# A change to a kernel

A Trainium2 kernel in raw Bass. Each change is traced through the code before it is run; then its result is given, and at the end why.

## The inputs

From the reference program:

~~~python
D_MODEL = 1024
BATCH = 1
SEQ = 1024
DEPTH = 1
CHUNK = 64
Q_BLOCK = 2 * CHUNK
N_META = 16
HEAD_DIM = 64
MIX_WIDTH = D_MODEL
ATTN_WIDTH = MIX_WIDTH // 2
CONV_WIDTH = MIX_WIDTH - ATTN_WIDTH
N_ATTN_HEADS = ATTN_WIDTH // HEAD_DIM
N_MIX_GROUPS = MIX_WIDTH // HEAD_DIM
CONV_K = 3
SPLIT_SIZES = (ATTN_WIDTH, ATTN_WIDTH, ATTN_WIDTH, N_ATTN_HEADS, CONV_WIDTH, CONV_WIDTH, CONV_WIDTH)
IN_WIDTH = sum(SPLIT_SIZES)
N_GROUPS = 4
EXPERTS_PER_GROUP = 8
N_EXPERTS = N_GROUPS * EXPERTS_PER_GROUP
TOP_K = 2
D_EXPERT = D_MODEL // 2
MOE_BLOCK = 128
EPS = 1e-6
kernel_name = "hymba_fox_shortconv_hmoe_block"
_drawn_inputs = setup_inputs
def setup_inputs(seed: int = 0) -> dict:
    key = jax.random.key(seed)
    ks = jax.random.split(key, 20)
    f32 = jnp.float32
    nrm = lambda k, shape, scale: jax.random.normal(k, shape, f32) * scale
    return {
        'x': nrm(ks[0], (BATCH, SEQ, D_MODEL), 1.0),
        'meta_tokens': nrm(ks[1], (N_META, D_MODEL), 1.0),
        'attn_norm': 1.0 + nrm(ks[2], (DEPTH, D_MODEL), 0.02),
        'w_in': nrm(ks[3], (DEPTH, D_MODEL, IN_WIDTH), D_MODEL ** -0.5),
        'b_forget': jax.random.uniform(ks[4], (DEPTH, N_ATTN_HEADS), f32, 1.0, 4.0),
        'conv_w': nrm(ks[5], (DEPTH, CONV_K, CONV_WIDTH), CONV_K ** -0.5),
        'mix_norm': 1.0 + nrm(ks[6], (DEPTH, MIX_WIDTH), 0.02),
        'w_out': nrm(ks[7], (DEPTH, MIX_WIDTH, D_MODEL), MIX_WIDTH ** -0.5),
        'ffn_norm': 1.0 + nrm(ks[8], (DEPTH, D_MODEL), 0.02),
        'w_router_group': nrm(ks[9], (DEPTH, D_MODEL, N_GROUPS), D_MODEL ** -0.5),
        'b_router_group': nrm(ks[10], (DEPTH, N_GROUPS), 0.01),
        'w_router_expert': nrm(ks[11], (DEPTH, D_MODEL, N_EXPERTS), D_MODEL ** -0.5),
        'b_router_expert': nrm(ks[12], (DEPTH, N_EXPERTS), 0.01),
        'w_gate': nrm(ks[13], (DEPTH, N_EXPERTS, D_MODEL, D_EXPERT), D_MODEL ** -0.5),
        'w_up': nrm(ks[14], (DEPTH, N_EXPERTS, D_MODEL, D_EXPERT), D_MODEL ** -0.5),
        'w_down': nrm(ks[15], (DEPTH, N_EXPERTS, D_EXPERT, D_MODEL), D_EXPERT ** -0.5),
        'final_norm': 1.0 + nrm(ks[16], (D_MODEL,), 0.02),
    }
def setup_inputs(seed=0):
    import zlib
    import numpy as np
    out = dict(_drawn_inputs(seed))
    spreads = {}
    factors = {'ffn_norm': 3.03, 'b_router_group': 6.559, 'b_router_expert': 6.368, 'final_norm': 2.858}
    for name, (base, spread) in spreads.items():
        noise = np.random.default_rng([zlib.crc32(name.encode()), seed]).standard_normal(out[name].shape)
        drawn = base * np.exp(spread * noise) if base else spread * noise
        out[name] = __import__('jax').numpy.asarray(drawn.astype(out[name].dtype))
    for name, factor in factors.items():
        out[name] = (out[name] * factor).astype(out[name].dtype)
    return out
~~~

## The kernel

This version passes the check below. Parts that the changes do not touch are left out, as marked.

~~~python
import concourse.bass as bass
from concourse import mybir
from contextlib import ExitStack, contextmanager
F32 = mybir.dt.float32
F32R = mybir.dt.float32r
BF16 = mybir.dt.bfloat16
I32 = mybir.dt.int32
U32 = mybir.dt.uint32
ACT = mybir.ActivationFunctionType
ALU = mybir.AluOpType
AX = mybir.AxisListType
P = 128
SEQ, META, D = 1024, 16, 1024
L = SEQ + META
NT = SEQ // P
KD = D // P
# ... lines 17 to 20 left out
NG, EPG, NE, DE = 4, 8, 32, 512
# ... lines 22 to 24 left out
BLK = 96
OVB = 2 * SEQ // BLK // 2 * 2 + 2
NBLK = NE + OVB
UNITS, UNIT = 6, 2048
NB_LESS = SEQ // BLK
BANK = 512
CH = 348
LP = 3 * CH
CHUNKS = [(b * CH, CH) for b in range(3)]
class Chain:
    def __init__(self, eng, sem):
        self.eng, self.sem, self.base, self.n, self.off = eng, sem, 0, 0, None
    def link(self, ins):
        ins.then_inc(self.sem, 1)
        self.n += 1
        self.eng.wait_ge(self.sem, self.base + self.n if self.off is None else self.off + (self.base + self.n))
    def enter(self, i, per):
        self.base, self.n, self.off, self.per = self.base + self.n, 0, i * per, per
    def leave(self, trips):
        assert self.n == self.per, (self.n, self.per)
        self.base, self.n, self.off = self.base + trips * self.per, 0, None
def wait_apart(eng, sem, value, passed):
# ... lines 47 to 58 stand in the diff
            self.sem = lambda name: used.append(named(name)) or used[-1]
            yield
            self.sem = named
            with self.nc.Block() as block:
                @block.gpsimd
                def _(pool):
                    for sem in used:
                        pool.sem_clear(sem)
    def sb(self, ctx, name, shape, dt):
        return ctx.enter_context(self.nc.sbuf_tensor(name, shape, dt))
    def ps(self, ctx, name, shape, dt=F32):
        return ctx.enter_context(self.nc.psum_tensor(name, shape, dt))
def constants(c, nc, mix_norm):
    made = c.sem("const_made")
    load = c.sem("const_load")
    steps = [
        (c.ident, 0.0), (c.maskneg, 0.0), (c.blkavg, 0.0), (c.tri, 1.0), (c.ones_bf, 1.0), (c.ident_bf, 0.0)]
    with nc.Block() as block:
        @block.sync
        def _(sp):
            for j in range(KD):
                sp.dma_start(c.mixg[:, j:j + 1], mix_norm[0, j * P:(j + 1) * P].rearrange("(p o) -> p o", o=1)).then_inc(load, 16)
            sp.wait_ge(load, 16 * KD)
        @block.gpsimd
        def _(pool):
            for buf, value in steps:
                nc.gpsimd.memset(buf[:], value).then_inc(made, 1)
            pool.wait_ge(made, len(steps))
            nc.gpsimd.affine_select(out=c.ident[:], in_=c.ident[:], compare_op=ALU.not_equal, fill=1.0, base=0,
                                    pattern=[[-1, P]], channel_multiplier=1)
            nc.gpsimd.affine_select(out=c.ident_bf[:], in_=c.ident_bf[:], compare_op=ALU.not_equal, fill=1.0, base=0,
                                    pattern=[[-1, P]], channel_multiplier=1)
            nc.gpsimd.affine_select(out=c.maskneg[:], in_=c.maskneg[:], compare_op=ALU.is_ge, fill=NEG, base=0,
                                    pattern=[[-1, P]], channel_multiplier=1)
            nc.gpsimd.affine_select(out=c.tri[:], in_=c.tri[:], compare_op=ALU.is_gt, fill=0.0, base=0,
                                    pattern=[[1, P]], channel_multiplier=-1).then_inc(made, 1)
        @block.vector
        def _(dve):
            dve.wait_ge(made, len(steps))
            nc.vector.memset(c.blkavg[0:HD, 0:HD], 1.0 / HD)
            nc.vector.memset(c.blkavg[HD:P, HD:P], 1.0 / HD)
            nc.vector.memset(c.eps[:], EPS)
def norm_and_transpose(c, nc, x, meta_tokens, attn_norm):
    with ExitStack() as ctx:
        xt = [c.sb(ctx, f"n_x{s}", [P, D], F32) for s in range(2)]
        zt = [c.sb(ctx, f"n_z{s}", [P, D], F32) for s in range(2)]
        gain = c.sb(ctx, "n_gain", [P, D], F32)
# ... lines 106 to 109 left out
        gain_in = c.sem("n_gain_in")
        x_in = [c.sem(f"n_x_in{s}") for s in range(2)]
        squared, scaled, turned, hi_done, lo_done = (c.sem("n_" + n) for n in
                                                     ("squared", "scaled", "turned", "hi_done", "lo_done"))
        own_a, passed = c.sem("n_own_a"), c.sem("n_passed")
        ROUNDS = NT // 2
        with nc.Block() as block:
            @block.sync
            def _(sp):
                sp.dma_start(xt[1][0:META, :], meta_tokens[:, :]).then_inc(x_in[1], 16)
                sp.dma_start(xt[0][:], x[0, 0:P, :]).then_inc(x_in[0], 16)
                sp.dma_start(gain[:], attn_norm[0, :].partition_broadcast(P)).then_inc(gain_in, 16)
                def load(i, u):
                    sp.wait_ge(scaled, i * 2 + (1 + u))
                    sp.dma_start(xt[u % 2][:], x[0, bass.ds(i * (2 * P) + u * P, P), :]).then_inc(x_in[u % 2], 16)
                load(0, 1)
                with sp.Fori(0, ROUNDS - 1) as i:
                    for u in range(2, 4):
                        load(i, u)
            @block.scalar
            def _(act):
# ... lines 131 to 133 left out
                def root(slot, m, arrived, before):
                    act.wait_ge(x_in[slot], arrived)
                    if before is not None:
                        act.wait_ge(turned, before)
# ... lines 138 to 144 left out
                def high(slot, n, m, col):
                    wait_apart(act, turned, n, passed)
# ... lines 147 to 164 left out
            def _(dve):
# ... lines 166 to 170 left out
                def low(slot, n, m, col):
                    dve.wait_ge(hi_done, n)
                    nc.vector.tensor_tensor(c.zl[:, :, bass.ds(col, m)],
                                            pz[slot][:].rearrange("p (k t) -> p k t", t=P)[:, :, 0:m],
                                            c.zh[:, :, bass.ds(col, m)].bitcast(F32), ALU.subtract).then_inc(lo_done, 1)
# ... lines 176 to 195 left out
            def _(pe):
                def turn(slot, n, m):
                    pe.wait_ge(scaled, n)
                    for k in range(KD):
                        last = nc.tensor.transpose(pz[slot][:, k * P:k * P + m], zt[slot][0:m, k * P:(k + 1) * P],
                                                   c.ident[0:m, 0:m])
                    last.then_inc(turned, 1)
                pe.sem_inc(turned, 1)
                turn(1, 2, META)
                with pe.Fori(0, ROUNDS) as i:
                    for u in range(2):
                        pe.wait_ge(lo_done, i * 2 + (1 + u))
                        turn(u, i * 2 + (3 + u), P)
# ... lines 209 to 217 left out
        for out, (at, n) in zip(outs, cols):
# ... lines 219 to 229 left out
def mixers(c, nc, w_in, b_forget, conv_w):
    GR = [tile_groups(i) for i in range(NT)] * 2
    STEPS = 2 * NT
    before = [sum(len(g) for g in GR[:s]) for s in range(STEPS + 1)]
    NGR = before[-1]
    NPV = STEPS // 2
    TAPS = 3
# ... lines 237 to 242 left out
    with ExitStack() as ctx:
        raw = [c.sb(ctx, f"a_raw{s}", [P, KD, P], F32) for s in range(2)]
# ... lines 245 to 267 left out
        F = {n: c.sem("f_" + n) for n in ("w_in", "w_hi", "w_lo", "multiplied", "y_done", "mag_done", "exp_done",
# ... lines 269 to 277 left out
        S = {n: c.sem("a_" + n) for n in names}
        raw_in = [c.sem(f"a_raw_in{s}") for s in range(2)]
# ... lines 280 to 294 left out
        with nc.Block() as block:
            @block.sync
            def _(sp):
                def load(i, t):
                    sp.wait_ge(S["split_lo"], i * WT + (t + 1))
                    col = (Q0, K0, V0, X0, C0, B0, Q0 + P, K0 + P)[t]
                    sp.dma_start(raw[t % 2][:], w_in[0, :, bass.ds(i * P + col, P)].rearrange("(k p) n -> p k n", p=P)
                                 ).then_inc(raw_in[t % 2], 16)
                sp.dma_start(f_w[:], w_in[0, :, F0:F0 + HEADS].rearrange("(k p) n -> p k n", p=P)).then_inc(F["w_in"], 16)
                sp.dma_start(f_bias[:], b_forget[0, :].rearrange("(p o) -> p o", o=1)).then_inc(F["w_in"], 16)
                for t in range(2):
                    load(0, t)
                for t in range(TAPS):
                    for f in range(FT):
                        sp.dma_start(taps[:, t * FT + f:t * FT + f + 1],
                                     conv_w[0, t, f * P:(f + 1) * P].rearrange("(p o) -> p o", o=1)).then_inc(S["taps_in"], 16)
# ... lines 311 to 326 left out
            def _(act):
                nc.scalar.preload_act_table_set(LN_AND_EXP)
                def split_high(i, t):
                    act.wait_ge(raw_in[t % 2], i * (16 * WT // 2) + 16 * (t // 2 + 1))
                    act.wait_ge(S["projected"], i * WT + (t + 1))
                    nc.scalar.activation(wh[t % 2][:], raw[t % 2][:], ACT.Copy).then_inc(S["split_hi"], 1)
                act.wait_ge(F["w_in"], 32)
# ... lines 334 to 342 left out
                with act.Fori(0, PAIRS) as i:
# ... lines 344 to 354 left out
                    nc.scalar.activation(qs[upper, 1, :], pj[upper, 0:SEQ], ACT.Copy, scale=HD ** -0.5).then_inc(S["q_hi"], 1)
# ... lines 356 to 374 left out
                    for s in range(STEPS + 2):
# ... lines 376 to 388 left out
                        if 1 <= s <= STEPS:
# ... lines 390 to 392 left out
                            for a, group in enumerate(GR[r]):
                                n = before[r] + a
                                act.wait_ge(S["turned"], i * NGR + (n + 1))
# ... lines 396 to 409 left out
                        if s == STEPS - 1:
                            act.wait_ge(S["gated"], i + 1)
                            nc.scalar.activation(u[:, 0:SEQ], cv[:, 0:SEQ], ACT.Square).then_inc(S["c_squared"], 1)
                            split(NEXT + 1)
                        if s == STEPS:
                            act.wait_ge(S["c_averaged"], i + 1)
                            nc.scalar.activation(u[:, 0:SEQ], s3[:, 0:SEQ], ACT.Ln, bias=c.eps[:, 0:1]).then_inc(S["c_ln"], 1)
                            act.wait_ge(S["c_ln"], i + 1)
                            nc.scalar.activation(u[:, 0:SEQ], u[:, 0:SEQ], ACT.Exp, scale=-0.5).then_inc(S["c_rooted"], 1)
                    act.wait_ge(S["o_scaled"], i + 1)
                    nc.scalar.activation(tp[0][:, 0:SEQ], o[:, 0:SEQ], ACT.Square).then_inc(S["squared"], 1)
                    act.wait_ge(S["averaged"], i + 1)
                    nc.scalar.activation(tp[1][:, 0:SEQ], s3[:, 0:SEQ], ACT.Ln, bias=c.eps[:, 0:1]).then_inc(S["o_ln"], 1)
                    act.wait_ge(S["o_ln"], i + 1)
                    nc.scalar.activation(tp[1][:, 0:SEQ], tp[1][:, 0:SEQ], ACT.Exp, scale=-0.5).then_inc(S["rooted"], 1)
            @block.vector
            def _(dve):
# ... lines 427 to 453 left out
                with dve.Fori(0, PAIRS) as i:
# ... lines 455 to 482 left out
                    for s in range(STEPS + 2):
                        if s >= 2 and s <= STEPS:
                            dve.wait_ge(S["turned"], i * NGR + before[s - 1])
                            if s % 2 == 0:
                                nc.vector.tensor_copy(meta_probs[:], tp[0][:, 0:META]).then_inc(S["meta_kept"], 1)
                        if s < STEPS:
# ... lines 489 to 494 left out
                            dve.sem_inc(S["passed"], 1)
# ... lines 496 to 530 left out
                        if s in (10, 11, 12):
                            t = s - 10
                            src = u[:, META - (TAPS - 1) + t:META - (TAPS - 1) + t + SEQ]
# ... lines 534 to 542 left out
                        if s == STEPS - 2:
                            dve.wait_ge(S["projected"], i * WT + 8)
                            nc.vector.tensor_tensor(cv[:, 0:SEQ], cv[:, 0:SEQ], pj[:, 0:SEQ], ALU.mult).then_inc(S["gated"], 1)
# ... lines 546 to 553 left out
                    def mix(value, root, col):
# ... lines 555 to 561 left out
                    nc.vector.tensor_tensor(o[:, BANK:SEQ], o[:, BANK:SEQ], pt[:], ALU.mult).then_inc(S["o_scaled"], 1)
# ... lines 563 to 565 left out
                    mix(o, tp[1], 0).then_inc(S["mixed"], 1)
                chain.leave(PAIRS)
            @block.tensor
            def _(pe):
# ... lines 570 to 595 left out
                with pe.Fori(0, PAIRS) as i:
# ... lines 597 to 623 left out
                    nc.tensor.transpose(s3[0:META, 2 * BANK:2 * BANK + P], o[:, 0:META], c.ident[:]).then_inc(S["v_turned"], 1)
                    for s in range(STEPS + 2):
# ... lines 626 to 650 left out
                        if 1 <= s <= STEPS:
                            r = s - 1
                            pe.wait_ge(S["probs"], i * STEPS + (r + 1))
                            for a, group in enumerate(GR[r]):
# ... lines 655 to 658 left out
                                for kt in group:
                                    if kt == "meta":
                                        pe.wait_ge(S["meta_kept"], i * NPV + (r + 1) // 2)
                                        for b, probs in enumerate((meta_probs[:], tp[1][:, 0:META])):
                                            mm = nc.tensor.transpose(pt[0:META, at + b * P:at + (b + 1) * P],
                                                                     probs, c.ident[:])
                                    else:
                                        mm = nc.tensor.transpose(pt[:, at:at + P],
                                                                 tp[r % 2][:, META + kt * P:META + (kt + 1) * P],
                                                                 c.ident[:])
                                    at += P
                                mm.then_inc(S["turned"], 1)
# ... lines 671 to 691 left out
def output_projection(c, nc, x, w_out, ffn_norm, w_rg, b_rg, w_re, b_re):
    NR = NG + NE
    SLOTS = 4
    with ExitStack() as ctx:
        raw = [c.sb(ctx, f"o_raw{s}", [P, D], F32) for s in range(SLOTS)]
        wh = c.sb(ctx, "o_wh", [P, KD, D], F32R)
        wl = c.sb(ctx, "o_wl", [P, KD, D], F32R)
        mh = [c.sb(ctx, f"o_mh{s}", [P, KD, P], F32R) for s in range(2)]
        ml = [c.sb(ctx, f"o_ml{s}", [P, KD, P], F32R) for s in range(2)]
        xt = [c.sb(ctx, f"o_x{s}", [P, D], F32) for s in range(2)]
        z2 = [c.sb(ctx, f"o_z2{s}", [P, D], F32) for s in range(2)]
        z2t = [c.sb(ctx, f"o_z2t{s}", [P, D], F32) for s in range(2)]
        gain = c.sb(ctx, "o_gain", [P, D], F32)
        blank = c.sb(ctx, "o_blank", [BLK, D], F32)
        wr = c.sb(ctx, "o_wr", [P, KD, NR], F32)
        br = c.sb(ctx, "o_br", [P, NR], F32)
        ss, ms, rs = (c.sb(ctx, "o_" + n, [P, 2], F32) for n in ("ss", "ms", "rs"))
        ph = [c.ps(ctx, f"o_ph{s}", [P, D]) for s in range(2)]
# ... lines 710 to 720 stand in the diff
            return buf[:].rearrange("p (k t) -> p k t", k=KD)
        ROUNDS = NT // 2
        with nc.Block() as block:
            @block.sync
            def _(sp):
                def weights(k):
                    if k >= SLOTS:
                        sp.wait_ge(S["w_lo"], k - SLOTS + 1)
                    sp.dma_start(raw[k % SLOTS][:], w_out[0, k * P:(k + 1) * P, :]).then_inc(raw_in[k % SLOTS], 16)
                for k in range(SLOTS):
# ... lines 731 to 733 left out
                for k in range(SLOTS, KD):
                    weights(k)
                sp.dma_start(gain[:], ffn_norm[0, :].partition_broadcast(P)).then_inc(small_in, 16)
# ... lines 737 to 740 left out
                def step(i, n, ahead):
# ... lines 742 to 745 left out
                    sp.dma_start(c.z2rows[bass.ds(i * (2 * P) + n * P, P), :], z2[n][:]).then_inc(stored[n], 16)
# ... lines 747 to 754 left out
            def _(pool):
                nc.gpsimd.memset(blank[:], 0.0).then_inc(S["blanked"], 1)
                pool.wait_ge(S["blanked"], 1)
                for b in range(NE, NBLK):
                    pool.wait_ge(S["multiplied"], 2 + 1 + (b - NE) * (NT - 1) // OVB)
                    pool.dma_start(c.yrows[b * BLK:(b + 1) * BLK, :], blank[:]).then_inc(S["blank_out"], 16)
                pool.wait_ge(S["blank_out"], 16 * OVB)
            @block.scalar
            def _(act):
                nc.scalar.preload_act_table_set(LN_AND_EXP)
                chain = Chain(act, S["own_a"])
                def mix_high(i, n):
                    wait_apart(act, S["multiplied"], i * 2 + (n + 1), S["passed"])
                    nc.scalar.activation(mh[n % 2][:], mix_tile(i, n), ACT.Copy).then_inc(S["m_hi"], 1)
                def step(i, n, ahead):
                    act.wait_ge(S["h2_done"], i * 2 + (n + 1))
                    act.wait_ge(stored[n], i * 16 + 16)
                    wait_apart(act, S["turned"], i * 2 + (n + 1), S["passed"])
# ... lines 773 to 778 left out
                    act.wait_ge(S["turned"], i * 2 + (n + 3))
                    act.wait_ge(S["logits"], i * 2 + (n + 1))
                    nc.scalar.activation(z2t[n][:], pz[:], ACT.Copy).then_inc(S["t_copied"], 1)
                for n in range(2):
                    mix_high(0, n)
                for k in range(KD):
                    act.wait_ge(raw_in[k % SLOTS], 16 * (k // SLOTS + 1))
                    nc.scalar.activation(wh[:, k, :], raw[k % SLOTS][:], ACT.Copy).then_inc(S["w_hi"], 1)
# ... lines 787 to 794 left out
            def _(dve):
# ... lines 796 to 801 left out
                def step(i, n, ahead):
# ... lines 803 to 810 left out
                    dve.wait_ge(S["logits"], i * 2 + (n + 3))
                    nc.vector.tensor_tensor(c.logits[:, bass.ds(i * 2 + n, 1), :].rearrange("p o n -> p (o n)"),
                                            pl[:, n * P:n * P + NR], br[:], ALU.add).then_inc(S["logits_out"], 1)
# ... lines 814 to 826 left out
            def _(pe):
                pe.sem_inc(S["multiplied"], 2)
                pe.sem_inc(S["turned"], 2)
                pe.sem_inc(S["logits"], 2)
# ... lines 831 to 834 left out
                def step(i, n, ahead):
# ... lines 836 to 842 left out
                    pe.wait_ge(S["t_copied"], i * 2 + (n + 1))
                    for k in range(KD):
                        mm = nc.tensor.transpose(pz[:, k * P:(k + 1) * P], z2[n][:, k * P:(k + 1) * P], c.ident[:])
                    mm.then_inc(S["turned"], 1)
# ... lines 847 to 850 left out
                    pe.wait_ge(S["t_copied"], i * 2 + (n + 2))
                    pe.wait_ge(S["logits_out"], i * 2 + (n + 1))
# ... lines 853 to 855 left out
                    mm.then_inc(S["logits"], 1)
                pe.sem_inc(S["t_copied"], 1)
                pe.sem_inc(S["logits_out"], 1)
# ... lines 859 to 869 left out
def route(c, nc, w_gate, w_up, w_down):
    with ExitStack() as ctx:
# ... lines 872 to 907 left out
        S = {n: c.sem("r_" + n) for n in ("made", "g_ready", "g_exp", "e_ready", "e_exp", "marked", "counted", "placed",
                                          "collected", "own")}
        tile4 = lambda ap: ap.rearrange("p t (g e) -> p t g e", e=EPG)
        with nc.Block() as block:
            @block.gpsimd
            def _(pool):
                nc.gpsimd.iota(iota_i[:], pattern=[[1, NE]], base=0, channel_multiplier=0)
                nc.gpsimd.iota(limits_i[:], pattern=[[BLK, NB_LESS]], base=BLK, channel_multiplier=0)
                nc.gpsimd.iota(row_i[:], pattern=[[1, BLK]], base=0, channel_multiplier=0)
                nc.gpsimd.iota(block_i[:], pattern=[[1, NBLK + 1]], base=0, channel_multiplier=0)
                nc.gpsimd.iota(lane_i[:], pattern=[[0, 1]], base=0, channel_multiplier=1).then_inc(S["made"], 1)
            @block.sync
            def _(sp):
                for j in range(UNITS):
                    to, src = unit(c.raw[j], j, 0, w_gate, w_up, w_down)
                    sp.dma_start(to, src).then_inc(c.raw_in[j], 16)
            @block.scalar
            def _(act):
                act.wait_ge(S["g_ready"], 1)
                nc.scalar.activation(gd[:], gd[:], ACT.Exp).then_inc(S["g_exp"], 1)
                act.wait_ge(S["e_ready"], 1)
                nc.scalar.activation(eexp[:], ediff[:], ACT.Exp).then_inc(S["e_exp"], 1)
            @block.tensor
            def _(pe):
                pe.wait_ge(S["marked"], 1)
                nc.tensor.matmul(p_in[:, 0:NT * NE], c.tri[:], both[:].rearrange("p t e -> p (t e)"), start=True, stop=True)
                nc.tensor.matmul(p_tot[:, 0:NT * NE], c.ones_bf[:], both[:].rearrange("p t e -> p (t e)"), start=True,
                                 stop=True).then_inc(S["counted"], 1)
                pe.wait_ge(S["placed"], 1)
                for out, values in ((p_lane, token_lane), (p_tile, token_tile)):
                    for n in range(2 * NT):
                        mm = nc.tensor.matmul(out[0:BLK, 0:NBLK + 1], in_row[:, n, :], values[:, n, :], start=n == 0,
                                              stop=n == 2 * NT - 1)
                mm.then_inc(S["collected"], 1)
            @block.vector
            def _(dve):
# ... lines 944 to 1026 left out
                link(V.tensor_copy(lanes[:], p_lane[0:BLK, 0:NBLK + 1]))
                link(V.scalar_tensor_tensor(out=c.row_tokens[:], in0=p_tile[0:BLK, 0:NBLK + 1], scalar=float(P),
                                            in1=lanes[:], op0=ALU.mult, op1=ALU.add))
def unit(raw, j, e, w_gate, w_up, w_down):
    if j < 4:
        n, part = DE, (w_gate, w_up)[j // 2][0, bass.ds(e, 1), (j % 2) * D // 2:(j % 2 + 1) * D // 2, :]
    else:
        n, part = D, w_down[0, bass.ds(e, 1), (j % 2) * DE // 2:(j % 2 + 1) * DE // 2, :]
    return raw[:].rearrange("p (k n) -> p k n", n=n), part.rearrange("o (k p) n -> p (o k) n", p=P)
def experts(c, nc, tag, pairs, block0, w_gate, w_up, w_down):
# ... lines 1037 to 1039 left out
    BY_DVE = [j for j in range(UNITS) if j != ON_POOL]
    ND = len(BY_DVE)
    raw = c.raw
    with ExitStack() as ctx:
        wh = [c.sb(ctx, f"{tag}_wh{s}", [P, UNIT], F32R) for s in range(RING)]
        wl = [c.sb(ctx, f"{tag}_wl{s}", [P, UNIT], F32R) for s in range(RING)]
        xg = [c.sb(ctx, f"{tag}_xg{s}", [BLK, D], F32) for s in range(2)]
        xh = [c.sb(ctx, f"{tag}_xh{s}", [P, KD * BLK], F32R) for s in range(2)]
        xl = [c.sb(ctx, f"{tag}_xl{s}", [P, KD * BLK], F32R) for s in range(2)]
        ids = [c.sb(ctx, f"{tag}_ids{s}", [BLK, 1], I32) for s in range(2)]
        act_g = c.sb(ctx, tag + "_act_g", [BLK, DE], F32)
        hid = c.sb(ctx, tag + "_hid", [BLK, DE], F32)
        hh = c.sb(ctx, tag + "_hh", [P, DE // P * BLK], F32R)
        hl = c.sb(ctx, tag + "_hl", [P, DE // P * BLK], F32R)
        ys = [c.sb(ctx, f"{tag}_ys{s}", [BLK, D], F32) for s in range(2)]
        pg = c.ps(ctx, tag + "_pg", [BLK, BANK])
        pu = c.ps(ctx, tag + "_pu", [BLK, BANK])
        px = c.ps(ctx, tag + "_px", [P, D])
        phid = c.ps(ctx, tag + "_phid", [P, BANK])
        py = c.ps(ctx, tag + "_py", [BLK, D])
        S = {n: c.sem(f"{tag}_{n}") for n in ("w_hi", "lo_dve", "lo_pool", "unit_used", "x_turned", "x_hi", "x_lo",
# ... lines 1061 to 1067 stand in the diff
        def banks4(ap):
            return ap.rearrange("p (b n) -> p b n", n=BANK)[:, :, 0:4 * BLK]
        def rounds(eng, body, last=None):
            if not dynamic:
                body(0, True)
                with eng.Fori(1, pairs) as i:
                    body(i, False)
                if last:
                    last(pairs)
                return
            n = eng.value_load(c.over_expert[0:1, OVB:OVB + 1], min_val=0, max_val=OVB // 2)
# ... lines 1079 to 1089 left out
        def done(N):
            return [N * ND + (ND + 1 + BY_DVE.index(j)) if j != ON_POOL else N + 2 for j in range(UNITS)]
        def products(N, j):
            return N * UNITS + (RING + j + 1)
# ... lines 1094 to 1096 left out
        with nc.Block() as block:
            @block.sync
            def _(sp):
                def load(i, first):
                    for u in range(2):
                        N = i * 2 + u
                        if dynamic:
                            e = sp.value_load(c.over_expert[0:1, bass.ds(N, 1)], min_val=0, max_val=NE - 1)
                        else:
                            e = N
                        if first and u == 0 and not dynamic:
                            continue
                        for j in range(UNITS):
                            sp.wait_ge(lo_sem(j), N * ND + (1 + BY_DVE.index(j)) if j != ON_POOL else N + 1)
                            to, src = unit(raw[j], j, e, w_gate, w_up, w_down)
                            sp.dma_start(to, src).then_inc(raw_in[j], 16)
                rounds(sp, load)
            @block.gpsimd
            def _(pool):
                pool.sem_inc(S["lo_pool"], 1)
                def gather(slot, column, n):
                    nc.gpsimd.tensor_copy(ids[slot][:], c.row_tokens[:, column]).then_inc(S["ids_ready"], 1)
                    wait_apart(pool, S["ids_ready"], n, S["passed"])
                    nc.gpsimd.indirect_dma_start(out=xg[slot][:], out_offset=None, in_=c.z2rows[:, :],
                                                 in_offset=bass.IndirectOffsetOnAxis(ap=ids[slot][:, 0:1], axis=0)
                                                 ).then_inc(gathered[slot], 16)
                def body(i, first):
                    for u in range(2):
                        N = i * 2 + u
                        if first and u == 0:
                            gather(0, slice(block0, block0 + 1), 1)
                        pool.wait_ge(S["x_turned"], N + 1)
                        gather(1 - u, bass.ds(N + (block0 + 1), 1), N + 2)
                        j = ON_POOL
                        s = (UNITS * u + j) % RING
                        pool.wait_ge(S["w_hi"], N * UNITS + (j + 1))
                        nc.gpsimd.tensor_tensor(wl[s][:], raw[j][:], wh[s][:].bitcast(F32),
                                                ALU.subtract).then_inc(S["lo_pool"], 1)
                def last(n):
                    pool.wait_ge(gathered[0], n * 16 + 16)
                rounds(pool, body, last)
            @block.scalar
            def _(act):
                def high(N, u, j):
                    s = (UNITS * u + j) % RING
                    act.wait_ge(raw_in[j], N * 16 + 16)
                    act.wait_ge(S["unit_used"], N * UNITS + (j + 1))
                    nc.scalar.activation(wh[s][:], raw[j][:], ACT.Copy).then_inc(S["w_hi"], 1)
# ... lines 1145 to 1149 left out
                def y_out(i, u, N):
# ... lines 1151 to 1154 left out
                    act.dma_start(c.yrows[bass.ds(N * BLK + block0 * BLK, BLK), :], ys[u][:]).then_inc(stored[u], 16)
# ... lines 1156 to 1174 left out
                def last(n):
                    y_out(n - 1, 1, n * 2 - 1)
                    for u in range(2):
                        wait_apart(act, stored[u], n * 16 + 16, S["passed"])
                rounds(act, body, last)
            @block.vector
            def _(dve):
# ... lines 1182 to 1188 left out
                def low(N, u, j):
                    s = (UNITS * u + j) % RING
                    dve.wait_ge(S["w_hi"], N * UNITS + (j + 1))
                    nc.vector.tensor_tensor(wl[s][:], raw[j][:], wh[s][:].bitcast(F32), ALU.subtract).then_inc(S["lo_dve"], 1)
# ... lines 1193 to 1212 left out
            def _(pe):
# ... lines 1214 to 1216 left out
                def turn_x(k, slot, arrived):
                    pe.wait_ge(gathered[slot], arrived)
# ... lines 1219 to 1223 left out
                def body(i, first):
                    for u in range(2):
# ... lines 1226 to 1231 left out
                        for j in range(4):
                            s = (UNITS * u + j) % RING
                            out = (pg, pu)[j // 2]
                            pe.wait_ge(lo_sem(j), ready[j])
                            for b in range(4):
                                k = (j % 2) * 4 + b
                                n = slice(b * DE, (b + 1) * DE)
                                mm = three_passes(nc, out[:], xh[u][:, k * BLK:(k + 1) * BLK], xl[u][:, k * BLK:(k + 1) * BLK],
                                                  wh[s][:, n], wl[s][:, n], k == 0, k == KD - 1)
# ... lines 1241 to 1250 left out
                        for j in (4, 5):
                            s = (UNITS * u + j) % RING
                            pe.wait_ge(lo_sem(j), ready[j])
                            for b in range(2):
                                k = (j - 4) * 2 + b
                                for half in range(2):
                                    n = slice(b * D + half * BANK, b * D + (half + 1) * BANK)
                                    mm = three_passes(nc, py[:, half * BANK:(half + 1) * BANK], hh[:, k * BLK:(k + 1) * BLK],
                                                      hl[:, k * BLK:(k + 1) * BLK], wh[s][:, n], wl[s][:, n], k == 0, k == 3)
                            mm.then_inc(S["unit_used"], 1)
                rounds(pe, body)
def combine(c, nc, final_norm, out):
    U = 4
    with ExitStack() as ctx:
        ids = [[c.sb(ctx, f"e_ids{u}{j}", [P, 1], I32) for j in range(2)] for u in range(U)]
        y = [[c.sb(ctx, f"e_y{u}{j}", [P, D], F32) for j in range(2)] for u in range(U)]
        acc = [c.sb(ctx, f"e_acc{u}", [P, D], F32) for u in range(U)]
        res = [c.sb(ctx, f"e_res{u}", [P, D], F32) for u in range(U)]
# ... lines 1269 to 1275 stand in the diff
            @block.gpsimd
            def _(pool):
                with pool.Fori(0, NT // U) as i:
                    for u in range(U):
                        pool.wait_ge(S["summed"], i * U + (u + 1))
                        for j in range(2):
                            nc.gpsimd.tensor_copy(ids[u][j][:], c.slot_of[:, bass.ds(i * U + (u + j * NT), 1)]
                                                  ).then_inc(S["ids_ready"], 1)
                            wait_apart(pool, S["ids_ready"], i * (2 * U) + (2 * u + j + 1), S["passed"])
                            nc.gpsimd.indirect_dma_start(out=y[u][j][:], out_offset=None, in_=c.yrows[:, :],
                                                         in_offset=bass.IndirectOffsetOnAxis(ap=ids[u][j][:, 0:1], axis=0)
                                                         ).then_inc(y_in[u][j], 16)
            @block.sync
            def _(sp):
                sp.dma_start(gain[:], final_norm[:].partition_broadcast(P)).then_inc(S["gain_in"], 16)
                with sp.Fori(0, NT // U) as i:
                    for u in range(U):
                        sp.wait_ge(S["done"], i * U + (U + u + 1))
                        sp.dma_start(out[0, bass.ds(i * (U * P) + u * P, P), :], res[u][:]).then_inc(stored[u], 16)
                for u in range(U):
                    sp.wait_ge(stored[u], 16 * (NT // U + 1))
            @block.scalar
            def _(act):
                nc.scalar.preload_act_table_set(LN_AND_EXP)
                chain = Chain(act, S["own_a"])
                with act.Fori(0, NT // U) as i:
                    chain.enter(i, 2 * U)
                    for u in range(U):
                        act.wait_ge(S["summed"], i * U + (U + u + 1))
                        act.wait_ge(stored[u], i * 16 + 16)
                        chain.link(nc.scalar.activation(res[u][:], acc[u][:], ACT.Square, accum_out=ss[:, u:u + 1]))
                        chain.link(nc.scalar.activation(ms[:, u:u + 1], ss[:, u:u + 1], ACT.Ln, scale=1.0 / D,
                                                        bias=c.eps[:, 0:1]))
                        nc.scalar.activation(rs[:, u:u + 1], ms[:, u:u + 1], ACT.Exp, scale=-0.5).then_inc(S["rooted"], 1)
                chain.leave(NT // U)
            @block.vector
            def _(dve):
                chain = Chain(dve, S["own"])
                dve.sem_inc(S["summed"], U)
                dve.sem_inc(S["done"], U)
                for u in range(U):
                    dve.sem_inc(stored[u], 16)
                dve.wait_ge(S["gain_in"], 16)
                def finish(i, u):
                    dve.wait_ge(S["rooted"], i * U + (u + 1))
                    nc.vector.scalar_tensor_tensor(out=res[u][:], in0=acc[u][:], scalar=rs[:, u:u + 1], in1=gain[:],
                                                   op0=ALU.mult, op1=ALU.mult).then_inc(S["done"], 1)
                with dve.Fori(0, NT // U) as i:
                    chain.enter(i, U)
                    for u in range(U):
                        h2 = c.mx[:, :, bass.ds(i * (U * P) + u * P, P)]
                        w = [c.weight[:, bass.ds(i * U + (u + j * NT), 1)] for j in range(2)]
                        for j in range(2):
                            dve.wait_ge(y_in[u][j], i * 16 + 16)
                        dve.wait_ge(S["done"], i * U + (u + 1))
                        chain.link(nc.vector.scalar_tensor_tensor(out=flat(acc[u][:]), in0=flat(y[u][0][:]), scalar=w[0],
                                                                  in1=h2, op0=ALU.mult, op1=ALU.add))
                        nc.vector.scalar_tensor_tensor(out=acc[u][:], in0=y[u][1][:], scalar=w[1], in1=acc[u][:],
                                                       op0=ALU.mult, op1=ALU.add).then_inc(S["summed"], 1)
                        if u >= 1:
                            finish(i, u - 1)
# ... lines 1337 to 1345 stand in the diff
        c.blkavg = c.sb(ctx, "blkavg", [P, P], F32)
        c.tri = c.sb(ctx, "tri", [P, P], BF16)
        c.ones_bf = c.sb(ctx, "ones_bf", [P, P], BF16)
        c.mixg = c.sb(ctx, "mixg", [P, KD], F32)
# ... lines 1350 to 1396 stand in the diff
    import numpy as _np
    import concourse.bacc as _bacc
    from concourse import mybir as _mybir
    from concourse.bass_utils import run_bass_kernel_spmd as _run
    nc = _bacc.Bacc("TRN2", target_bir_lowering=False, num_devices=1)
    arrays, args = {}, []
    for name in _INS:
        a = _np.ascontiguousarray(inputs[name])
        arrays[f"in_{name}_dram"] = a
        args.append(nc.dram_tensor(f"in_{name}_dram", a.shape, _mybir.dt.from_np(a.dtype), kind="ExternalInput").ap())
    out = nc.dram_tensor("out_0_dram", (1, SEQ, D), F32, kind="ExternalOutput").ap()
# ... lines 1408 to 1410 left out
~~~

## The check

Each version is built for the chip and then run in the instruction-level simulator with its race detector on. The run must end, and the outputs must be finite and agree with the reference within bounds. A version can fail by a data race, a semaphore race, a deadlock, NaN or inf, wrong values, a read of memory that it has not written, or a refusal by the build. The simulator fills memory that was never written with NaN and refuses most reads of bytes that still belong to an earlier tile.

## Change 1, to the kernel above

~~~diff
--- before.py
+++ after.py
@@ -47,12 +47,14 @@
     eng.wait_ge(sem, value)
     eng.sem_inc(passed, 1)
 class Core:
-    def __init__(self, nc):
-        self.nc = nc
+    def __init__(self, nc, ctx):
+        self.nc, self.ctx = nc, ctx
     def sem(self, name):
         return self.sems.enter_context(self.nc.semaphore(name))
+    def lasting_sem(self, name):
+        return self.ctx.enter_context(self.nc.semaphore(name))
     @contextmanager
-    def stage(self):
+    def semaphores(self):
         used = []
         with ExitStack() as self.sems:
             named = self.sem
@@ -710,11 +712,12 @@
         pz = c.ps(ctx, "o_pz", [P, D])
         pl = c.ps(ctx, "o_pl", [P, BANK])
         S = {n: c.sem("o_" + n) for n in ("w_hi", "w_lo", "m_hi", "m_lo", "multiplied", "h2_done", "squared", "z2_done",
-                                          "turned", "t_copied", "logits", "logits_out", "blanked", "blank_out", "own_a", "passed")}
+                                          "turned", "t_copied", "logits", "logits_out", "blanked", "own_a", "passed")}
         raw_in = [c.sem(f"o_raw_in{s}") for s in range(SLOTS)]
         x_in = [c.sem(f"o_x_in{s}") for s in range(2)]
         stored = [c.sem(f"o_stored{s}") for s in range(2)]
         small_in = c.sem("o_small_in")
+        S["blank_out"] = c.lasting_sem("o_blank_out")
         def mix_tile(i, n):
             return c.mx[:, :, bass.ds(i * (2 * P) + n * P, P)]
         def three(buf):
@@ -1061,7 +1064,7 @@
                                               "silu_done", "h_done", "h_turned", "h_hi", "h_lo",
                                               "y_copied", "ids_ready", "passed")}
         raw_in = [c.sem(f"{tag}_raw_in{j}") for j in range(UNITS)] if dynamic else c.raw_in
-        gathered = [c.sem(f"{tag}_gathered{s}") for s in range(2)]
+        gathered = [c.lasting_sem(f"{tag}_gathered{s}") for s in range(2)]
         stored = [c.sem(f"{tag}_stored{s}") for s in range(2)]
         def tiles4(ap):
             return ap.rearrange("p (b n) -> p b n", n=4 * BLK)
@@ -1269,7 +1272,7 @@
         gain = c.sb(ctx, "e_gain", [P, D], F32)
         ss, ms, rs = (c.sb(ctx, "e_" + n, [P, U], F32) for n in ("ss", "ms", "rs"))
         S = {n: c.sem("e_" + n) for n in ("gain_in", "ids_ready", "summed", "rooted", "done", "own", "own_a", "passed")}
-        y_in = [[c.sem(f"e_y_in{u}{j}") for j in range(2)] for u in range(U)]
+        y_in = [[c.lasting_sem(f"e_y_in{u}{j}") for j in range(2)] for u in range(U)]
         stored = [c.sem(f"e_stored{u}") for u in range(U)]
         flat = lambda ap: ap.rearrange("p (k t) -> p k t", k=KD)
         with nc.Block() as block:
@@ -1337,9 +1340,9 @@
                     finish(i, U - 1)
                 chain.leave(NT // U)
 def program(nc, x, meta_tokens, attn_norm, w_in, b_forget, conv_w, mix_norm, w_out, ffn_norm, w_router_group,
-            b_router_group, w_router_expert, b_router_expert, w_gate, w_up, w_down, final_norm, out, debug=None):
+            b_router_group, w_router_expert, b_router_expert, w_gate, w_up, w_down, final_norm, out):
     with ExitStack() as ctx:
-        c = Core(nc)
+        c = Core(nc, ctx)
         c.ident = c.sb(ctx, "ident", [P, P], F32)
         c.ident_bf = c.sb(ctx, "ident_bf", [P, P], BF16)
         c.maskneg = c.sb(ctx, "maskneg", [P, P], BF16)
@@ -1350,47 +1353,28 @@
         c.eps = c.sb(ctx, "eps", [P, 1], F32)
         c.mx = c.sb(ctx, "mx", [P, KD, SEQ], F32)
         c.negcum = nc.dram_tensor("negcum", [HEADS, L], F32, kind="Internal").ap()
-        with c.stage():
-            constants(c, nc, mix_norm)
-        with ExitStack() as zctx:
-            c.zh = c.sb(zctx, "zh", [P, KD, LP], F32R)
-            c.zl = c.sb(zctx, "zl", [P, KD, LP], F32R)
-            with c.stage():
-                norm_and_transpose(c, nc, x, meta_tokens, attn_norm)
-            if debug == "z":
-                return dump(c, nc, out, c.zh[:, :, META:L].bitcast(F32))
-            with c.stage():
-                mixers(c, nc, w_in, b_forget, conv_w)
-            if debug == "mix":
-                return dump(c, nc, out, c.mx[:])
         c.logits = c.sb(ctx, "logits", [P, NT, NG + NE], F32)
-        c.z2rows = nc.dram_tensor("z2rows", [SEQ, D], F32, kind="Internal").ap()
-        c.yrows = nc.dram_tensor("yrows", [NBLK * BLK, D], F32, kind="Internal").ap()
-        with c.stage():
-            output_projection(c, nc, x, w_out, ffn_norm, w_router_group, b_router_group, w_router_expert, b_router_expert)
-        if debug == "h2":
-            return dump(c, nc, out, c.mx[:])
         c.weight = c.sb(ctx, "weight", [P, 2 * NT], F32)
         c.slot_of = c.sb(ctx, "slot_of", [P, 2 * NT], I32)
         c.over_expert = c.sb(ctx, "over_expert", [1, OVB + 1], I32)
         c.row_tokens = c.sb(ctx, "row_tokens", [BLK, NBLK + 1], I32)
-        c.raw = [c.sb(ctx, f"raw{j}", [P, UNIT], F32) for j in range(UNITS)]
-        c.raw_in = [ctx.enter_context(nc.semaphore(f"first_raw_in{j}")) for j in range(UNITS)]
-        with c.stage():
+        c.z2rows = nc.dram_tensor("z2rows", [SEQ, D], F32, kind="Internal").ap()
+        c.yrows = nc.dram_tensor("yrows", [NBLK * BLK, D], F32, kind="Internal").ap()
+        with c.semaphores():
+            constants(c, nc, mix_norm)
+            with ExitStack() as zctx:
+                c.zh = c.sb(zctx, "zh", [P, KD, LP], F32R)
+                c.zl = c.sb(zctx, "zl", [P, KD, LP], F32R)
+                norm_and_transpose(c, nc, x, meta_tokens, attn_norm)
+                mixers(c, nc, w_in, b_forget, conv_w)
+            output_projection(c, nc, x, w_out, ffn_norm, w_router_group, b_router_group, w_router_expert, b_router_expert)
+            c.raw = [c.sb(ctx, f"raw{j}", [P, UNIT], F32) for j in range(UNITS)]
+            c.raw_in = [c.lasting_sem(f"first_raw_in{j}") for j in range(UNITS)]
             route(c, nc, w_gate, w_up, w_down)
-        with c.stage():
+        with c.semaphores():
             experts(c, nc, "m", NE // 2, 0, w_gate, w_up, w_down)
-        with c.stage():
             experts(c, nc, "x", None, NE, w_gate, w_up, w_down)
-        with c.stage():
             combine(c, nc, final_norm, out)
-def dump(c, nc, out, src, n=KD):
-    s = nc.alloc_semaphore(name="dump")
-    with nc.Block() as block:
-        @block.sync
-        def _(sp):
-            sp.dma_start(out[0].rearrange("(p k) t -> p k t", k=KD)[:, 0:n, :], src).then_inc(s, 16)
-            sp.wait_ge(s, 16)
 _INS = ["x", "meta_tokens", "attn_norm", "w_in", "b_forget", "conv_w", "mix_norm", "w_out", "ffn_norm", "w_router_group",
         "b_router_group", "w_router_expert", "b_router_expert", "w_gate", "w_up", "w_down", "final_norm"]
 def kernel(**inputs):
~~~

### Trace

1. The diff, hunk by hunk.
 - `Core.__init__` takes `ctx`. `lasting_sem` enters a semaphore on `ctx`. `stage` is renamed `semaphores`.
 - `output_projection`: `blank_out` moves from `c.sem` to `c.lasting_sem`, entered in `S` under the same key.
 - `experts`: `gathered[0..1]` become lasting, for tags m and x.
 - `combine`: the eight `y_in[u][j]` become lasting.
 - `program`: `debug` and `dump` go. `logits`, `weight`, `slot_of`, `over_expert`, `row_tokens` are allocated before `zh`/`zl`. Seven stages become two groups. `c.raw_in` comes from `lasting_sem`.

2. Python names. `c = Core(nc, ctx)` matches the new signature. The printed uses of `c.stage()` are all replaced, and `dump` was called only on debug branches that are gone. `S["blank_out"]` is set before the Block in which the Pool body does `.then_inc(S["blank_out"], 16)`. `self.sem` in `semaphores` is replaced by the recording lambda and restored by `self.sem = named`; the second group takes `named` again and finds the method. `lasting_sem` does not go through the lambda, so its semaphores are never in `used`. The call of `program` lies in left-out lines; `debug` was an optional trailing argument.

3. Do two stages in one group now share a semaphore number? Within a group every semaphore stays entered on `self.sems` until the group ends, so numbers are distinct. Prefixes are `const_`, `n_`, `f_`/`a_`, `o_`, `r_` in the first group and `m_`, `x_`, `e_` in the second. `x_gathered0` and `m_gathered0` differ. Each function starts its own counts from 0, and each still gets fresh semaphores apart from `c.raw_in`, so no other wait inherits a value from an earlier stage.

4. Semaphore total. The Trainium skill gives 256 per NeuronCore. First group: constants 2; norm at least 1+2+5+2 = 10; output 15+4+2+2+1 = 24; route 10; mixers `F`, `names` and others, partly left out. Excluding mixers that is 46, plus lasting 1+6 = 7, so 53. The mixers would have to fill what is left of the 256 on the core, of which some are reserved, and about ten lines of names hold fewer. Second group: m 15+2 = 17, x 15+6+2 = 23, combine 8+4 = 12, so 52; lasting in all 1+6+2+2+8 = 19, giving 71. Both fit, even allowing some reserved numbers.

5. Lasting semaphores: values.
 - `blank_out`: Pool adds 16 for each b from 32 to 53, so OVB = 22 stores, and waits `16 * OVB` = 352. It starts unused. Its only writer and waiter are these lines.
 - `m_gathered[0]`: 16 at the first gather, then one per pair. With `pairs` = 16, `last(n)` waits 16*16+16 = 272, after 17 gathers into slot 0: the initial one and one for each odd N. This is unchanged. The number may be one freed by the first group, but it was cleared there before release.
 - `x_gathered` is separate, starting at 0 again.
 - `y_in[u][j]`: trips i = 0, 1 wait 16 and 32. Both increments are waited by DVE.
 - `raw_in[j]`: route adds 16; m waits `N * 16 + 16`, so 16 at N = 0 is route's load, as planned. It was outside the cleared set before as well.

6. Can a clear strike a lasting one, or a live one? The clear loop walks `used` only. At the end of the first group the only DMAs still to be consumed are the six `raw` loads, counted on lasting `raw_in`. `blank_out` was awaited. At the end of the second group combine waits for `stored` (48) and DVE consumed `y_in`. No clear meets a pending increment in the printed lines.

7. Removed Blocks: each stage's end had a clearing Block, which also sat between stages. What orders, say, `c.tri` and `c.eps` written in constants before the readers in later functions? No explicit wait follows them: the Pool's last `affine_select(...).then_inc(made, 1)` raises `made` to 7 and nobody waits for 7. In the old version the next thing was `pool.sem_clear(made)`. That clear would race with this increment unless the exit of the function's own Block already waited for the engines to finish. The passing version had the pattern and was clean, so the function's Block exit carries the order, and those Blocks all remain. The same exits order freed SBUF and PSUM reuse between norm, mixers, output and route.

8. Data across stages: `z2rows` is stored by SP in output and gathered by Pool in m. The final wait on `stored` is in output's left-out lines, untouched. `yrows` zeros are awaited on `blank_out` at 352. m's row stores are awaited by `last` in ACT. x's stores likewise. Then combine gathers. None leaned on a clear.

9. Buffers moved earlier. `logits`: [P,8,36] fp32 = 1152 B; `weight` 64; `slot_of` 64; `over_expert` 23*4 = 92; `row_tokens` 55*4 = 220. The sum is 1592 B before padding, now live also during norm, mixers and output (`logits` was already live there). Their writers and readers are as before: `logits` by output's DVE, the rest by route, under the same names. Is mixers short of space? Persistent plus `zh`/`zl` is about 32768 + 2*33408 + 3.6 KiB, near 101 KiB, against about 208 KiB. The mixers' buffers are mostly left out, so the total cannot be formed; the growth is small. `c.raw` (6*8192 B) is still allocated after output has released its buffers.

10. Release order. The first group's semaphores are released while `o_blank_out` and `first_raw_in*` stay held, out of stack order. Whether the builder minds is not printed, and the Trainium skill does not say. Each is a separate context manager on an ExitStack, and no printed line relies on a stack order.

11. Forecast. No semaphore is shared, no count changes, and the barriers that carried data stay. The riskiest new condition is the missing clearing Block between constants and norm, closed by the exit of constants' own Block as step 7 derives. The residue is SBUF space in mixers and out-of-order release at build time. A pass is expected.

Verdict before the run: it passes the check (chance of passing: 85 in 100).

### Result

The version passed the check.

## Why change 1 passed

A near version failed with a semaphore race:

~~~text
SemaphoreRace: Pool (I-5987) drains, which waits for semaphore $222 e_y_in00 to reach 288, the software DGE's count for the DMAs it queued on it, but the semaphore is at 32 after being decremented or cleared without a dma_reset: on hardware Pool is still waiting (dma_reset the semaphore before clearing it).
~~~

From that version to this one:

~~~diff
--- before.py
+++ after.py
@@ -48,8 +48,10 @@
     eng.sem_inc(passed, 1)
 class Core:
-    def __init__(self, nc):
-        self.nc = nc
+    def __init__(self, nc, ctx):
+        self.nc, self.ctx = nc, ctx
     def sem(self, name):
         return self.sems.enter_context(self.nc.semaphore(name))
+    def lasting_sem(self, name):
+        return self.ctx.enter_context(self.nc.semaphore(name))
     @contextmanager
     def semaphores(self):
@@ -711,9 +713,10 @@
         pl = c.ps(ctx, "o_pl", [P, BANK])
         S = {n: c.sem("o_" + n) for n in ("w_hi", "w_lo", "m_hi", "m_lo", "multiplied", "h2_done", "squared", "z2_done",
-                                          "turned", "t_copied", "logits", "logits_out", "blanked", "blank_out", "own_a", "passed")}
+                                          "turned", "t_copied", "logits", "logits_out", "blanked", "own_a", "passed")}
         raw_in = [c.sem(f"o_raw_in{s}") for s in range(SLOTS)]
         x_in = [c.sem(f"o_x_in{s}") for s in range(2)]
         stored = [c.sem(f"o_stored{s}") for s in range(2)]
         small_in = c.sem("o_small_in")
+        S["blank_out"] = c.lasting_sem("o_blank_out")
         def mix_tile(i, n):
             return c.mx[:, :, bass.ds(i * (2 * P) + n * P, P)]
@@ -1062,5 +1065,5 @@
                                               "y_copied", "ids_ready", "passed")}
         raw_in = [c.sem(f"{tag}_raw_in{j}") for j in range(UNITS)] if dynamic else c.raw_in
-        gathered = [c.sem(f"{tag}_gathered{s}") for s in range(2)]
+        gathered = [c.lasting_sem(f"{tag}_gathered{s}") for s in range(2)]
         stored = [c.sem(f"{tag}_stored{s}") for s in range(2)]
         def tiles4(ap):
@@ -1270,5 +1273,5 @@
         ss, ms, rs = (c.sb(ctx, "e_" + n, [P, U], F32) for n in ("ss", "ms", "rs"))
         S = {n: c.sem("e_" + n) for n in ("gain_in", "ids_ready", "summed", "rooted", "done", "own", "own_a", "passed")}
-        y_in = [[c.sem(f"e_y_in{u}{j}") for j in range(2)] for u in range(U)]
+        y_in = [[c.lasting_sem(f"e_y_in{u}{j}") for j in range(2)] for u in range(U)]
         stored = [c.sem(f"e_stored{u}") for u in range(U)]
         flat = lambda ap: ap.rearrange("p (k t) -> p k t", k=KD)
@@ -1340,5 +1343,5 @@
             b_router_group, w_router_expert, b_router_expert, w_gate, w_up, w_down, final_norm, out):
     with ExitStack() as ctx:
-        c = Core(nc)
+        c = Core(nc, ctx)
         c.ident = c.sb(ctx, "ident", [P, P], F32)
         c.ident_bf = c.sb(ctx, "ident_bf", [P, P], BF16)
@@ -1367,8 +1370,8 @@
             output_projection(c, nc, x, w_out, ffn_norm, w_router_group, b_router_group, w_router_expert, b_router_expert)
             c.raw = [c.sb(ctx, f"raw{j}", [P, UNIT], F32) for j in range(UNITS)]
-            c.raw_in = [c.sem(f"first_raw_in{j}") for j in range(UNITS)]
+            c.raw_in = [c.lasting_sem(f"first_raw_in{j}") for j in range(UNITS)]
             route(c, nc, w_gate, w_up, w_down)
+        with c.semaphores():
             experts(c, nc, "m", NE // 2, 0, w_gate, w_up, w_down)
-        with c.semaphores():
             experts(c, nc, "x", None, NE, w_gate, w_up, w_down)
             combine(c, nc, final_norm, out)
~~~

The riskiest place is `pool.sem_clear(sem)` meeting semaphores that Pool's software-DGE DMAs increment. The rule is the message's: the DGE keeps a count per semaphore, and a clear without `dma_reset` leaves it standing.

Recount for the near version. There `y_in` came from `c.sem`, and `experts(c, nc, "m", ...)` shared the first group. `e_y_in00` gets one DMA in each of two trips: 32, the value reported. The count was 288, so 256 came from earlier DMAs on $222. `m_gathered1` gets 16 gathers, 16 × 16 = 256; `m_gathered0` would give 272 and `blank_out` 352. Likely, then, $222 was `m_gathered1`, cleared and released with the first group and taken again; the message does not name the earlier owner.

Here `lasting_sem` enters `blank_out`, `gathered` and `y_in` on `self.ctx`, outside `used`. They are neither cleared nor released before `program` ends, so value and count agree: 352 for `blank_out`, 272 and 256 for m, 32 for each `y_in`. The first group clears no Pool-DMA semaphore on the printed lines.

The passing kernel before the change also cleared `gathered`; what spared it, perhaps number assignment, is not printed.

On a chip. No chip run of this version is shown, and a pass in the simulator leaves that open.

The trace in hindsight. The forecast was right, but the decisive rule was only partly reached. Step 2 found that lasting semaphores are "never in `used`", and step 5 recounted their totals correctly. Step 6 asked only whether a clear meets a pending increment; it never considered the DGE's count surviving a clear, so the purpose of `lasting_sem` went unseen.

Step 1 is false in "Seven stages become two groups": constants, norm, mixers, output, route, two experts and combine make eight.

Steps 4 and 10 rested on the unseen mixers names and on builder behaviour; step 9 left the mixers' space open. The result settles that semaphores, space and out-of-order release were accepted by the build.

To carry over. When semaphores are grouped, cleared and reused, check each one that Pool's DMAs increment: by the message, a clear without `dma_reset` leaves the software DGE's count behind, and a later owner of that number inherits it.
